# Multi-branch attention and gated mixing layer with top-4 mixture of experts

A Trainium2 kernel in raw Bass, and a series of changes to it. Each change is traced through the code, then its result is given.

The tensor, vector and scalar engines each walk the same list of steps from `schedule()`. Steps named in `ROTATING` are numbered jobs: the tensor engine fills `bank[n % 3]`, the consumer waits for `s_job` to reach `n + 1`, and it hands the bank back through `s_taken[n % 3]`. Before their loops, the vector and scalar engines normalise `mem_tok` together, passing `stat` columns back and forth through `s_ss`, `s_ms` and `s_rt`; the `xn` step does the same for `x1`. The sync engine streams weight blocks through a four-slot ring and then the expert chunks, while the GPSIMD queue loads small constants and the caches. Ordering between engines is by explicit semaphores, and each group of loads has its own.

## The inputs

The reference program's inputs, by name, type and shape:

~~~text
x_prompt: float32 [1, 256, 1024]
x_sample: float32 [8, 1, 1024]
cache_win0_kv: float32 [1, 8, 128, 2, 4, 64]
cache_win1_kv: float32 [1, 8, 512, 2, 4, 64]
cache_win2_kv: float32 [1, 8, 2048, 2, 4, 64]
cache_mem_kv: float32 [1, 8, 256, 2, 4, 128]
mem_prompt: float32 [1, 256, 1024]
rel_bias: float32 [32, 12]
norm_mix: float32 [1, 1024]
norm_mem: float32 [1, 1024]
w_in: float32 [1, 1024, 6912]
ln_v_g: float32 [1, 512]
ln_v_b: float32 [1, 512]
w_spatial: float32 [1, 4, 128, 128]
b_spatial: float32 [1, 4, 128]
w_mem_kv: float32 [1, 1024, 1024]
w_branch_a: float32 [1, 512, 1024]
w_branch_b: float32 [1, 256, 1024]
w_branch_c: float32 [1, 512, 1024]
w_out: float32 [1, 1024, 1024]
norm_ffn: float32 [1, 1024]
w_router: float32 [1, 1024, 32]
b_router: float32 [1, 32]
w_gate_up: float32 [1, 32, 1024, 2048]
b_gate_up: float32 [1, 32, 2048]
w_down: float32 [1, 32, 1024, 1024]
b_down: float32 [1, 32, 1024]
norm_final: float32 [1024]
~~~

## The kernel

This version passes the check below. Parts that the changes do not touch are left out, as marked.

~~~python
import math
from contextlib import ExitStack
import concourse.bass as bass
import numpy as np
from concourse import mybir
F32 = mybir.dt.float32
BF16 = mybir.dt.bfloat16
I32 = mybir.dt.int32
U32 = mybir.dt.uint32
ALU = mybir.AluOpType
ACT = mybir.ActivationFunctionType
AX = mybir.AxisListType
P = 128
D = 1024
KD = D // P
SEQ = 256
NS = 8
NT = SEQ + NS
TILES = ((0, 128), (128, 128), (256, NS))
PAIRS = ((128, 1), (512, 4), (2048, 16))
NG = len(PAIRS)
HPG = 4
NH = NG * HPG
HD = 64
BW = NH * HD
REL_BUCKETS = 32
REL_MAX_DIST = 2048
AG = 4
NM = 256
CH = 4
CD = 128
E = 32
TOPK = 4
EPS = 1e-6
NEG = -1e30
LIMIT = 7.0
ALPHA = 1.702
C_SCALE = 1.0 / math.sqrt(CD)
B_SCALE = 1.0 / math.sqrt(HD)
SLOTS = 64
PASSES = -(-NT // SLOTS)
CHUNKS = KD + KD // 2
USED = CHUNKS - 2
PAIRED = KD // 2
PARTS = 3
HANK = 384
QO, KO, VO, UO, ZO, CO, GO = 0, BW, 2 * BW, 3 * BW, 3 * BW + 512, 3 * BW + 1024, 3 * BW + 1536
def t5_bucket(dist):
    dist = np.maximum(np.asarray(dist), 0)
    exact = REL_BUCKETS // 2
    ratio = np.log(np.maximum(dist, exact) / exact) / math.log(REL_MAX_DIST / exact)
    large = np.minimum(exact + (ratio * (REL_BUCKETS - exact)).astype(np.int32), REL_BUCKETS - 1)
    return np.where(dist < exact, dist, large).astype(np.int32)
def shape_constants():
# ... lines 55 to 73 left out
    samp[t5_bucket(0), NG] = 1
    return {"square": c, "hankel": hank.reshape(REL_BUCKETS + 1, -1), "sample": samp.reshape(REL_BUCKETS, -1)}
def mixer_blocks(w_in, w_mem_kv, w_branch_a, w_branch_b, w_branch_c, w_out):
    def cols(w, a, b):
        return w[0, :, a:b].rearrange("(k p) c -> p k c", p=P)
    def whole(w, p):
        return w[0].rearrange("(k p) c -> p k c", p=p)
    out = [("memk", cols(w_mem_kv, 0, 512)), ("memv", cols(w_mem_kv, 512, 1024))]
    out += [("in0", cols(w_in, 0, 512)), ("in1", cols(w_in, 512, 1024)), ("in2", cols(w_in, 1024, 1536))]
    out += [("v0", cols(w_in, VO, VO + 512)), ("v1", cols(w_in, VO + 512, VO + 768))]
    out += [("qc", cols(w_in, CO, CO + 512)), ("zv", cols(w_in, ZO, ZO + 512)), ("zu", cols(w_in, UO, UO + 512))]
    for n, (i, w, p) in {"a": (0, w_branch_a, P), "c": (2, w_branch_c, P), "b": (1, w_branch_b, HD)}.items():
        g = GO + i * D
        out += [("g" + n + "0", cols(w_in, g, g + 512)), ("w" + n, whole(w, p)), ("g" + n + "1", cols(w_in, g + 512, g + D))]
    out += [("o0", cols(w_out, 0, 512)), ("o1", cols(w_out, 512, 1024))]
    return out
def schedule():
    s = [("vec",)] + [("memT", k) for k in range(KD)] + [("xn",)] + [("kc", h) for h in range(CH)] + [("xT", k) for k in range(KD)]
    s += [("vc", t) for t in range(2)] + [("kct", t) for t in range(2)]
    s += [("q", m) for m in range(6)] + [("rel", g) for g in range(NG)] + [("sbias",), ("wsp",)] + [("k", m) for m in range(6)]
    s += [("v", t, 0) for t in range(3)] + [("v", t, 1) for t in range(3)]
    s += [("kt", t, n) for t in range(3) for n in range(2)] + [("qc", m) for m in range(4)]
    s += [("qs", 0), ("qs", 1), ("qcs",), ("vts",), ("selfb",)]
    big = [("zv", t) for t in range(3)] + [("zu", m) for m in range(4)]
    for b in range(NS):
        if b == 3:
            s += [("norm_v",)]
        s += [("sk", b, 0), ("sk", b, 1), ("skc", b)]
        if b < len(big):
            s += [big[b]]
    s += [("vat",), ("sp", 0), ("sp", 1), ("sp", 2), ("sp", 3), ("slog",)]
    units = [("C", h, t) for t in range(2) for h in range(CH)] + [("B", h, t) for t in range(2) for h in range(HPG)]
    for n in range(len(units) + 2):
        if n < len(units):
            s += [("score", n, units[n])]
        if n < 16:
            s += [("p" if n % 2 == 0 else "g", "a", n // 2)]
        if 1 <= n <= len(units):
            s += [("turn", n - 1, units[n - 1])]
        if n >= 2:
            s += [("mix", n - 2, units[n - 2])]
        if n == 4:
            s += [("ssum",)]
    for b in range(NS):
        s += [("sv", b)]
    for br in "cb":
        if br == "b":
            s += [("bias",)]
        for m in range(KD):
            s += [("p", br, m), ("g", br, m)]
    s += [("wos", 0), ("wos", 1), ("wo", 0, 0), ("woz", 0), ("wo", 0, 1), ("woz", 1), ("scale", 0), ("hi", 2), ("hi", 0)]
    s += [("wo", 1, 0), ("xt", 2, 0), ("xt", 0, 0), ("rest", 2), ("wo", 1, 1), ("xt", 0, 1), ("xt", 1, 0), ("scale", 1), ("xt", 1, 1)]
    s += [("rest", 0), ("hi", 1), ("lo", 2), ("rt",), ("rest", 1), ("lg",), ("top",), ("lo", 0), ("lo", 1), ("pos",)]
    return s
ROTATING = {"vec", "wsp", "rel", "sbias", "memT", "kc", "xT", "vc", "kct", "q", "k", "v", "kt", "qc", "qs", "qcs", "vts",
            "selfb", "sk", "skc", "zv", "zu", "vat", "sp", "p", "g", "ssum", "sv", "wos", "wo", "woz", "xt", "rt", "lg", "pos"}
LAST_USE = {("kc", 3): 0, ("vc", 1): 1, ("q", 3): 2, ("k", 1): 3, ("k", 5): 4, ("v", 2, 0): 5, ("v", 2, 1): 6, ("qc", 3): 7,
# ... lines 131 to 137 left out
NORMED = {2: 0, 0: 1, 1: 2}
ROWS_DONE = {("wo", 0, 0): 1, ("woz", 0): 2, ("wo", 0, 1): 3, ("woz", 1): 4, ("wo", 1, 0): 5, ("wo", 1, 1): 6}
def build(nc, I, C, O):
# ... lines 141 to 146 left out
    with ExitStack() as ctx:
        def sb(name, shape, dt=F32):
            return ctx.enter_context(nc.sbuf_tensor(name, shape, dt))
        def sem(name):
            return ctx.enter_context(nc.semaphore(name))
# ... lines 152 to 154 left out
        def block_view(name, p=P):
            n = block_at[name] % 4
            k = blocks[block_at[name]][1].shape[1]
            c = blocks[block_at[name]][1].shape[2]
            return ring[0:p, n * 4096:n * 4096 + k * c].rearrange("p (k c) -> p k c", k=k)
        def chunk_slot(k):
            return k if k < 4 else 4 + (k - 2) % 8
        def chunk_view(k):
            n = chunk_slot(k)
            return weights_at[:, n * 2048:(n + 1) * 2048]
# ... lines 165 to 267 left out
        ones_b = sb("ones_b", [P, P], BF16)
        psum = ctx.enter_context(nc.psum_tensor("psum", [P, 8 * 512], F32))
        bank = [psum[:, n * 512:(n + 1) * 512] for n in range(4)]
        wide = [psum[:, (4 + 2 * n) * 512:(6 + 2 * n) * 512] for n in range(2)]
        p_h, p_hT, p_y, p_x = psum[:, 0:1024], psum[:, 1024:2048].rearrange("p (k s) -> p k s", k=KD), wide[0][:, 0:512], wide[0][:, 512:1024]
        p_a = [[psum[:, n * 512:n * 512 + NT] for n in pair_of] for pair_of in ((2, 3), (6, 7))]
        p_gT = wide[1][:, 0:NT]
        square_out = (wide[1], bT_all, wide[0])
        rel_rows = nc.dram_tensor("rel_rows", [NG, HPG, HANK], F32)
        s_sq, s_vecr, s_wsp, s_rel, s_sels, s_lnw, s_bsp, s_w00 = (sem("in_" + n) for n in (
            "square", "vectors", "wsp", "rel", "sample", "lnw", "bsp", "w00"))
        s_router_in, s_gfin_in, s_brow_in, s_grow_in = sem("in_router"), sem("in_gfin"), sem("in_brow"), sem("in_g_ffn_row")
        s_mem_in = [sem(f"in_mem{t}") for t in range(2)]
        s_x_in, s_xagain = sem("in_x"), sem("in_x_again")
        s_block_in = [sem(f"block_in{n}") for n in range(4)]
        s_chunk_in = [sem(f"chunk_in{n}") for n in range(CHUNKS)]
        s_used = sem("chunks_used")
        s_job = sem("job_done")
        s_taken = [sem(f"taken{n}") for n in range(3)]
        s_done = {n: sem("ready_" + n) for n in (
            "ones", "vec", "wspT", "rel_aug", "hrow", "sbias", "xn", "memn", "memT", "xT", "kcT", "kvc", "q", "k", "v", "ktok", "qc",
            "qs", "vts", "sdiag", "selfb", "sk", "va", "vraw", "uT", "aT", "sexp", "sprob", "parmax", "bs", "cs", "th", "merged",
            "masks", "posm", "bexp", "lgs")}
        s_hstore, s_hank, s_kv_in, s_kv_used, s_out = sem("hankel_stored"), sem("in_hankel"), sem("kv_in"), sem("kv_used"), sem("out")
        s_kvin = [sem(f"kv_in{n}") for n in range(2)]
        s_kvout, s_kvcout, s_vaout = sem("out_kv"), sem("out_memkv"), sem("out_chunk_v")
        s_copy = sem("out_shift")
        s_score, s_max, s_exp, s_prob, s_turned, s_pt, s_mixed, s_mixout = (sem("att_" + n) for n in (
            "scores", "max", "exp", "probs", "turned", "probs_t", "mixed", "out"))
        s_ss, s_ms, s_rt, s_rs = sem("sum_squares"), sem("mean_square"), sem("root"), sem("inv_root")
        s_tmax, s_texp = sem("top_shifted"), sem("top_exp")
        s_accout = sem("experts_summed")
        s_dve, s_act = sem("dve_step"), sem("act_step")
        s_p, s_pg, s_selb, s_gath, s_xf, s_gu, s_h, s_hturn, s_silu, s_actv, s_ytok, s_gturn, s_gT, s_scat, s_acc, s_y = (
            sem("moe_" + n) for n in ("select", "gated_select", "bias_select", "gathered", "x_rows", "gate_up", "h", "h_turned", "silu",
                                      "act", "y_tok", "g_turned", "gT", "scattered", "added", "y"))
        s_yzero, s_bdown = sem("y_tok_zeroed"), sem("in_b_down")
        s_bhi, s_bmid, s_bias, s_bres = (sem("bias_" + n) for n in ("high", "mid", "done", "rest"))
        s_xq, s_scale, s_xhi, s_xrest, s_xmid, s_xlo = (sem("rows_" + n) for n in ("gained", "scale", "high", "rest", "mid", "low"))
        s_acczero = sem("acc_zeroed")
        s_iota = sem("iota")
        s_finj, s_fin, s_finT = sem("final_turned"), sem("final_rows"), sem("final_added")
        def taken(eng, *s):
            eng.wait_ge(s_taken[job[s] % 3], job[s] // 3 + 1)
        block = ctx.enter_context(nc.Block())
        @block.sync
        def _(sp):
            with nc.allow_non_contiguous_dma(reason="small vectors"):
                for t in range(2):
                    sp.dma_start(mem_tok[:, t, :], I["mem_prompt"][0, t * P:(t + 1) * P, :]).then_inc(s_mem_in[t], 16)
                sp.dma_start(x1[:, 0:2, :], I["x_prompt"][0].rearrange("(t p) c -> p t c", p=P)).then_inc(s_x_in, 16)
                sp.dma_start(x1[0:NS, 2, :], I["x_sample"][:, 0, :]).then_inc(s_x_in, 16)
            copies = []
            for b in range(NS):
                copies.append((2, slice(b, b + 1)))
                if b == 3:
                    copies.append((1, slice(0, 4)))
            copies += [(1, slice(4, 8)), (0, slice(0, 8))]
            def shift(g, bs):
                w = PAIRS[g][0]
                src = caches[g][0, bs, 1:w].rearrange("b w a h c -> b (w a h c)")
                dst = O[6 + g][0, bs, 0:w - 1].rearrange("b w a h c -> b (w a h c)")
                sp.dma_start(dst, src).then_inc(s_copy, 16)
            for n, (name, src) in enumerate(blocks):
                if n >= 4:
                    sp.wait_ge(s_job, last_job[n - 4])
                sp.dma_start(block_view(name, src.shape[0]), src).then_inc(s_block_in[n % 4], 16)
                if 10 <= n and copies:
                    shift(*copies.pop(0))
                if name == "gc1":
                    sp.wait_ge(s_mixed, 2 * (CH + HPG))
                    sp.dma_start(x1[:, 0:2, :], I["x_prompt"][0].rearrange("(t p) c -> p t c", p=P)).then_inc(s_xagain, 16)
                    sp.dma_start(x1[0:NS, 2, :], I["x_sample"][:, 0, :]).then_inc(s_xagain, 16)
                    sp.wait_ge(s_kvcout, 16)
                    sp.dma_start(brow, I["b_gate_up"][0]).then_inc(s_brow_in, 16)
                    sp.dma_start(g_row, I["norm_ffn"].to_broadcast([P, D])).then_inc(s_grow_in, 16)
            for c in copies:
                shift(*c)
            def chunk(e, k):
                s = chunk_slot(k)
                if k < KD:
                    src = I["w_gate_up"][0, e, k * P:(k + 1) * P, :]
                    dst = chunk_view(k)
                else:
                    r = (k - KD) * 2 * P
                    src = I["w_down"][0, e, r:r + 2 * P, :].rearrange("(p j) c -> p j c", p=P)
                    dst = chunk_view(k).rearrange("p (j c) -> p j c", j=2)
                sp.dma_start(dst, src).then_inc(s_chunk_in[s], 16)
            def chunk_dyn(e, k):
                s = chunk_slot(k)
                if k < KD:
                    src = I["w_gate_up"][0, bass.ds(e, 1), k * P:(k + 1) * P, :].rearrange("e p c -> p (e c)")
                    dst = chunk_view(k)
                else:
                    r = (k - KD) * 2 * P
                    src = I["w_down"][0, bass.ds(e, 1), r:r + 2 * P, :].rearrange("e (p j) c -> p (e j) c", p=P)
                    dst = chunk_view(k).rearrange("p (j c) -> p j c", j=2)
                sp.dma_start(dst, src).then_inc(s_chunk_in[s], 16)
            for k in range(CHUNKS):
                if k < 4:
                    sp.wait_ge(s_mixed, 2 * (CH + HPG))
                    taken(sp, "sv", NS - 1)
                else:
                    sp.wait_ge(s_job, last_job[{6: 17, 8: 18, 10: 19, 4: 20}[chunk_slot(k) // 2 * 2]])
                chunk(0, k)
            def one_expert(n33, n32, e):
                for k in range(CHUNKS):
                    if k == CHUNKS - 1:
                        sp.wait_ge(s_y, n33 + 1)
                    elif k == KD - 1:
                        sp.wait_ge(s_gu, n32 * 2)
                    elif k < KD:
                        sp.wait_ge(s_used, n32 * USED + (k + 1 - USED))
                    else:
                        sp.wait_ge(s_used, n32 * USED + (k - USED))
                    chunk_dyn(e, k)
# ... lines 384 to 386 left out
            flag = sp.value_load(over[0:1, 0:1], min_val=0, max_val=NT)
            with sp.If(flag > SLOTS):
                with sp.Fori(1, PASSES) as ps:
                    with sp.Fori(0, E) as e:
                        one_expert(ps * (E + 1) + e, ps * E + e, e)
            sp.wait_ge(s_fin, 1)
            sp.dma_start(O[0][0, 0:P], x1[:, 0, :]).then_inc(s_out, 16)
            sp.wait_ge(s_fin, 2)
            sp.dma_start(O[0][0, P:2 * P], x1[:, 1, :]).then_inc(s_out, 16)
            sp.wait_ge(s_fin, 3)
            sp.dma_start(O[1][:, 0, :], x1[0:NS, 2, :]).then_inc(s_out, 16)
            sp.wait_ge(s_out, 48)
            sp.wait_ge(s_copy, 16 * 11)
        @block.gpsimd
        def _(pool):
            nc.gpsimd.iota(iota[:], [[1, SLOTS * PASSES]], base=1, channel_multiplier=0,
                           allow_small_or_imprecise_dtypes=True).then_inc(s_iota, 1)
            pool.wait_ge(s_x_in, 32)
            with nc.allow_non_contiguous_dma(reason="small vectors"):
                pool.dma_start(wsp[:], I["w_spatial"][0].rearrange("g i j -> i g j")).then_inc(s_wsp, 16)
                pool.dma_start(rel[0:REL_BUCKETS, :], I["rel_bias"]).then_inc(s_rel, 16)
                pool.dma_start(selh.rearrange("p g x -> p (g x)"), C["hankel"]).then_inc(s_rel, 16)
                pool.dma_start(sels.rearrange("p g x -> p (g x)"), C["sample"]).then_inc(s_sels, 16)
                pool.dma_start(lnw[:, 0, :], I["ln_v_g"].to_broadcast([P, 512])).then_inc(s_lnw, 16)
                pool.dma_start(lnw[:, 1, :], I["ln_v_b"].to_broadcast([P, 512])).then_inc(s_lnw, 16)
                pool.dma_start(bsp[:].rearrange("p g i -> p (g i)"),
                              I["b_spatial"].rearrange("d g i -> d (g i)").to_broadcast([P, AG * P])).then_inc(s_bsp, 16)
                pool.dma_start(w00[:], I["w_spatial"][:, :, 0, 0].to_broadcast([P, AG])).then_inc(s_w00, 16)
                pool.dma_start(wr[:], I["w_router"][0].rearrange("(k p) e -> p k e", p=P)).then_inc(s_router_in, 16)
                pool.dma_start(br[:], I["b_router"].to_broadcast([P, E])).then_inc(s_router_in, 16)
            taken(pool, "rel", NG - 1)
            pool.dma_start(rel_rows[:].rearrange("g h x -> h g x"), hrow).then_inc(s_hstore, 16)
            pool.wait_ge(s_hstore, 16)
            src = bass.AP(rel_rows, 0, [[1, P], [HANK, NH], [1, 2 * P]])
            taken(pool, "xT", KD - 1)
            pool.dma_start(hank, src).then_inc(s_hank, 16)
            def stream(n):
                b, a = n % NS, n // NS
                if n >= 2:
                    pool.wait_ge(s_kv_used, n - 1)
                for g, (w, dil) in enumerate(PAIRS):
                    src = caches[g][0, b, :, a].rearrange("(j r) h c -> j r (h c)", r=dil)[:, 0, :]
                    pool.dma_start(kv_b[n % 2][:, g, :], src).then_inc(s_kvin[n % 2], 16)
                src = I["cache_mem_kv"][0, b, :, a].rearrange("(t p) h c -> p t (h c)", p=P)
                pool.dma_start(kv_c[n % 2], src).then_inc(s_kvin[n % 2], 16)
# ... lines 432 to 463 left out
        def _(pe):
            def mm(out, lhsT, rhs, start=True, stop=True, **kw):
                return nc.tensor.matmul(out, lhsT, rhs, start=start, stop=stop, **kw)
            def turn(out, in_, n):
                return nc.tensor.transpose(out, in_, ident[0:n, 0:n])
            landed = set()
            def weights(name):
                n = block_at[name]
                if name not in landed:
                    pe.wait_ge(s_block_in[n % 4], 16 * (n // 4 + 1))
                    landed.add(name)
                return block_view(name, blocks[n][1].shape[0])
            def wide_tile(out, w, m, rhs, kn=KD):
                for k in range(kn):
                    last = mm(out, w[:, k, m * P:(m + 1) * P], rhs[:, k, :], k == 0, k == kn - 1)
                return last
            def row_tile(out, lhs, w, t, n):
                t0, tn = TILES[t]
                for k in range(KD):
                    last = mm(out[0:tn, 0:n], lhs[:, k, t0:t0 + tn], w[:, k, 0:n], k == 0, k == KD - 1)
                return last
            pe.wait_ge(s_sq, 16)
            pe.wait_ge(s_done["ones"], 2)
            for s in steps:
# ... lines 488 to 493 left out
                if kind == "vec":
                    pe.wait_ge(s_vecr, 48)
                    last = turn(o[:, 0:3 * KD], vecr[:], 3 * KD)
                elif kind == "wsp":
                    pe.wait_ge(s_wsp, 16)
                    for g in range(AG):
                        last = turn(o[:, g * P:(g + 1) * P], wsp[:, g, :], P)
                elif kind == "rel":
                    g, = a
                    pe.wait_ge(s_rel, 32)
                    last = mm(o[0:HPG, 0:HANK], rel[:, g * HPG:(g + 1) * HPG], selh[:, g, :])
                elif kind == "sbias":
                    pe.wait_ge(s_sels, 16)
                    for g in range(NG):
                        h4 = slice(g * HPG, (g + 1) * HPG)
# ... lines 509 to 515 left out
                elif kind == "xT":
                    k, = a
                    pe.wait_ge(s_done["xn"], 1)
                    for t, (t0, tn) in enumerate(TILES):
                        last = turn(o[:, t0:t0 + tn], x1[0:tn, t, k * P:(k + 1) * P], tn)
# ... lines 521 to 582 left out
                elif kind == "p":
                    br_, m = a
                    if br_ == "a":
                        pe.wait_ge(s_done["aT"], 1 + AG)
                        last = wide_tile(o[:, 0:NT], weights("wa"), m, uT, AG)
                    elif br_ == "c":
                        taken(pe, "sv", NS - 1)
                        pe.wait_ge(s_mixout, 2 * (CH + HPG))
                        last = wide_tile(o[:, 0:NT], weights("wc"), m, qcT, CH)
                    else:
# ... lines 593 to 680 left out
                elif kind == "rt":
                    pe.wait_ge(s_router_in, 32)
                    for x in (("xt", 2, 0), ("xt", 0, 0), ("xt", 0, 1), ("xt", 1, 0), ("xt", 1, 1)):
                        taken(pe, *x)
# ... lines 685 to 701 left out
            def gather(count):
                pe.wait_ge(s_p, count)
                for k in range(KD):
                    ks, out = slice(k * P, (k + 1) * P), p_x[:, k * SLOTS:(k + 1) * SLOTS]
                    for t in range(2):
                        for n in range(PARTS):
                            mm(out, xparts[:, n, t, ks], sel_p[:, t, :], t + n == 0, False)
                    last = mm(out, xparts[0:PARTS * E, 0, 2, ks], sel_p[0:PARTS * E, 2, :], False, True)
                last.then_inc(s_gath, 1)
            def scatter(n33, j):
                if j >= 2:
                    pe.wait_ge(s_acc, n33 * KD + 2 * (j - 1))
                cs = slice(j * P, (j + 1) * P)
                mm(p_a[j % 2][0], y_upper[:, cs], gT[0:SLOTS, :])
                mm(p_a[j % 2][1], y_lower[:, cs], gT[SLOTS:2 * SLOTS, :]).then_inc(s_scat, 1)
            def turn_gates():
                for t, (t0, tn) in enumerate(TILES):
                    last = turn(p_gT[:, t0:t0 + tn], sel_g[0:tn, t, :], tn)
                last.then_inc(s_gturn, 1)
            def column_pair(out, stationary, left, right, first, final):
                mm(out[0:SLOTS], stationary, left, first, final, skip_group_check=True)
                return mm(out[SLOTS:2 * SLOTS], stationary, right, first, final, skip_group_check=True)
# ... lines 724 to 799 left out
        def _(dve):
            done = [0]
            def seq(ins):
                done[0] += 1
                ins.then_inc(s_dve, 1)
                dve.wait_ge(s_dve, done[0])
            def rms_scale(r, n, count):
                dve.wait_ge(s_ss, count)
                nc.vector.tensor_scalar(r, r, 1.0 / n, EPS, ALU.mult, ALU.add).then_inc(s_ms, 1)
            V = nc.vector
            V.memset(ones[:], 1.0).then_inc(s_done["ones"], 1)
            seq(V.memset(stat[:], 1.0))
            V.memset(rel[REL_BUCKETS:REL_BUCKETS + 1, :], 1.0).then_inc(s_done["ones"], 1)
            rms_scale(stat[:, 0:2], D, 2)
            dve.wait_ge(s_rt, 1)
            seq(V.reciprocal(stat[:, 0:2], stat[:, 0:2]))
            for t in range(2):
                ins = V.tensor_scalar(mem_tok[:, t, :], mem_tok[:, t, :], stat[:, t:t + 1], None, ALU.mult)
                if t == 0:
                    seq(ins)
            ins.then_inc(s_done["memn"], 1)
            for s in steps:
                kind, a = s[0], s[1:]
                if kind in ROTATING:
                    n = job[s]
                    o = bank[n % 3]
                    free = s_taken[n % 3]
                    def ready(n=n):
                        dve.wait_ge(s_job, n + 1)
                    def own(n=n):
                        dve.wait_ge(s_taken[n % 3], n // 3 + 1)
                if kind == "vec":
                    ready()
                    V.tensor_copy(vec[:], o[:, 0:3 * KD]).then_inc(free, 1)
                    own()
                elif kind == "wsp":
                    ready()
                    V.tensor_tensor(wspT[:], o.rearrange("p (g i) -> p g i", g=AG),
                                        triu.unsqueeze(1).to_broadcast([P, AG, P]), ALU.mult).then_inc(free, 1)
                elif kind == "sbias":
                    ready()
                    V.tensor_copy(sbias[:], o[:, 0:2 * NH]).then_inc(free, 1)
                    own()
                elif kind == "memT":
                    k, = a
                    ready()
                    V.tensor_scalar(memT[:, k, :], o[:, 0:NM], g_mem[:, k:k + 1], None, ALU.mult).then_inc(free, 1)
                elif kind == "xn":
                    rms_scale(stat[:, 2:5], D, 5)
                    dve.wait_ge(s_rt, 2)
                    seq(V.reciprocal(stat[:, 2:5], stat[:, 2:5]))
                    for t, (_, tn) in enumerate(TILES):
                        ins = V.tensor_scalar(x1[0:tn, t, :], x1[0:tn, t, :], stat[0:tn, 2 + t:3 + t], None, ALU.mult)
                        if t < 2:
                            seq(ins)
                    ins.then_inc(s_done["xn"], 1)
                elif kind == "xT":
                    k, = a
                    ready()
                    V.tensor_scalar(hT[:, k, :], o[:, 0:NT], g_mix[:, k:k + 1], None, ALU.mult).then_inc(free, 1)
                elif kind == "q":
                    ready()
                    V.tensor_scalar(qT[:, a[0], :], o[:, 0:NT], B_SCALE, None, ALU.mult).then_inc(free, 1)
                elif kind == "kt":
                    t, n2 = a
                    tn = TILES[t][1]
                    ready()
                    V.tensor_copy(k_tok[0:tn, t, n2 * 384:(n2 + 1) * 384], o[0:tn, 0:384]).then_inc(free, 1)
# ... lines 868 to 907 left out
                elif kind == "norm_v":
# ... lines 909 to 913 left out
                    dve.sem_inc(s_ms, 1)
                    dve.wait_ge(s_rt, 3)
                    seq(V.reciprocal(stat[:, 8:11], stat[:, 8:11]))
                    dve.wait_ge(s_lnw, 32)
                    for t, (_, tn) in enumerate(TILES):
                        v = va[0:tn, t, :]
# ... lines 920 to 923 left out
                elif kind == "vat":
                    dve.wait_ge(s_bsp, 16)
                    dve.wait_ge(s_w00, 16)
                    taken(dve, "zu", AG - 1)
                    ready()
                    t3 = tmp[0][:, 0:AG * NS].rearrange("p (g b) -> p g b", g=AG)
                    V.tensor_tensor(t3, o[:, 0:AG * NS].rearrange("p (g b) -> p g b", g=AG),
                                        w00[:].unsqueeze(2).to_broadcast([P, AG, NS]), ALU.mult).then_inc(free, 1)
                    own()
                    seq(V.tensor_tensor(t3, t3, bsp[:, :, 0:1].to_broadcast([P, AG, NS]), ALU.add))
                    V.tensor_tensor(uT[:, :, SEQ:NT], uT[:, :, SEQ:NT], t3, ALU.mult).then_inc(s_done["aT"], 1)
                elif kind == "sp":
# ... lines 936 to 938 left out
                    V.tensor_tensor(t2, o[:, 0:SEQ].rearrange("p (t i) -> p t i", t=2),
                                        bsp[:, g, :].unsqueeze(1).to_broadcast([P, 2, P]), ALU.add).then_inc(free, 1)
                    own()
                    seq(V.tensor_tensor(uT[:, g, 0:SEQ], uT[:, g, 0:SEQ], tmp[1][:, 0:SEQ], ALU.mult))
# ... lines 943 to 964 left out
                elif kind == "ssum":
                    ready()
                    seq(V.tensor_tensor(smax[:, 0:NS * NH], o[:, 0:NS * NH], sself[:], ALU.add))
                    V.tensor_copy(smax[:, NS * NH:], o[:, NS * NH:NS * (NH + 2 * CH)]).then_inc(free, 1)
                    own()
                    t3 = stot[:, 0:NS * HPG].rearrange("p (b h) -> p b h", b=NS)
# ... lines 971 to 984 left out
                elif kind == "sv":
                    b, = a
                    ready()
                    seq(V.tensor_tensor(bT[:, :, SEQ + b:SEQ + b + 1], o[0:HD, 0:HPG].unsqueeze(2), vself[:, :, b:b + 1], ALU.add))
                    V.tensor_copy(qcT[:, :, SEQ + b:SEQ + b + 1], o[:, HPG:HPG + CH].unsqueeze(2)).then_inc(free, 1)
                    dve.sem_inc(s_kv_used, 1)
                elif kind == "score":
# ... lines 992 to 994 left out
                    if what == "C":
                        seq(V.tensor_reduce(m, wide[0][:, 0:NM], AX.X, ALU.max))
                        V.tensor_scalar(m, m, -C_SCALE, None, ALU.mult).then_inc(s_max, 1)
                    else:
                        nk = (t + 1) * P
                        src = wide[0][:, 0:768].rearrange("p (g k) -> p g k", g=NG)[:, :, 0:nk]
                        seq(V.tensor_reduce(m, src, AX.XY, ALU.max))
                        V.tensor_scalar(m, m, -1.0, None, ALU.mult).then_inc(s_max, 1)
                    dve.wait_ge(s_exp, n2 + 1)
                    r = stat[:, 18 + n2 % 2:19 + n2 % 2]
# ... lines 1005 to 1007 left out
                    else:
                        pv = probs[n2 % 2].rearrange("p (g k) -> p g k", g=NG)[:, :, 0:(t + 1) * P]
                    V.tensor_scalar(pv, pv, r, None, ALU.mult).then_inc(s_prob, 1)
                elif kind == "mix":
                    n2, (what, h, t) = a
# ... lines 1013 to 1018 left out
                elif kind == "g":
# ... lines 1020 to 1026 left out
                    if br_ == "a":
                        if m == 0:
                            taken(dve, "kct", 1)
                        V.tensor_scalar(merged[:, m, :], tmp[i % 2], 0.5, None, ALU.mult).then_inc(s_done["merged"], 1)
                    else:
                        seq(V.scalar_tensor_tensor(merged[:, m, :], tmp[i % 2], 0.5, merged[:, m, :], ALU.mult, ALU.add))
                        dve.sem_inc(s_done["merged"], 1)
                elif kind in ("wo", "woz"):
                    t, n2 = a if kind == "wo" else (2, a[0])
                    tn = TILES[t][1]
                    cs = slice(n2 * 512, (n2 + 1) * 512)
                    dve.wait_ge(s_xagain, 32)
                    dve.wait_ge(s_grow_in, 16)
                    ready()
                    V.tensor_tensor(x1[0:tn, t, cs], x1[0:tn, t, cs], o[0:tn, :], ALU.add).then_inc(free, 1)
                    own()
                    V.tensor_tensor(xr[0:tn, t, cs], x1[0:tn, t, cs], g_row[0:tn, cs], ALU.mult).then_inc(s_xq, 1)
                elif kind == "xt":
                    t, n2 = a
# ... lines 1046 to 1050 left out
                elif kind == "scale":
# ... lines 1052 to 1054 left out
                    seq(V.tensor_tensor(stat[:, cs], stat[:, cs.start + 8:cs.stop + 8], stat[:, cs.start + 11:cs.stop + 11], ALU.add))
                    V.tensor_scalar(stat[:, cs], stat[:, cs], 1.0 / D, EPS, ALU.mult, ALU.add).then_inc(s_ms, 1)
                    dve.wait_ge(s_rt, 4 + g)
                    V.reciprocal(stat[:, cs], stat[:, cs]).then_inc(s_scale, 1)
                elif kind == "rest":
                    t, = a
# ... lines 1061 to 1083 left out
                elif kind == "lg":
                    ready()
                    dve.wait_ge(s_router_in, 32)
                    dve.wait_ge(s_scale, 2)
                    for t, (_, tn) in enumerate(TILES):
                        ins = V.scalar_tensor_tensor(lg[0:tn, t, :], o[0:tn, t * E:(t + 1) * E], stat[0:tn, 24 + NORMED[t]:25 + NORMED[t]],
                                                     br[0:tn, :], ALU.mult, ALU.add)
                        if t < 2:
                            seq(ins)
                    ins.then_inc(free, 1)
                    own()
                elif kind == "top":
# ... lines 1096 to 1111 left out
            def count_over():
                n = job[("pos",)]
                seq(V.tensor_reduce(most, bank[n % 3][0:1, 3 * E:4 * E], AX.X, ALU.max))
                V.tensor_copy(over[:], most).then_inc(s_taken[n % 3], 1)
                dve.wait_ge(s_taken[n % 3], n // 3 + 1)
                dve.sem_inc(s_done["posm"], 1)
            def gate_weights():
                dve.wait_ge(s_texp, 1)
                seq(V.tensor_tensor(gw, ex, msk, ALU.mult))
                seq(V.tensor_reduce(gsum, gw, AX.X, ALU.add))
                seq(V.reciprocal(gsum, gsum))
                seq(V.tensor_tensor(gw, gw, gsum.unsqueeze(2).to_broadcast([P, 3, E]), ALU.mult))
                seq(V.tensor_scalar(gws[:], gw, 1.0 / ALPHA, None, ALU.mult))
                seq(V.memset(sel_b, 0.0))
                gate_slots = sel_g.rearrange("p t (a z e) -> p t a z e", a=2, z=2)
                seq(V.memset(sel_g, 0.0))
                V.tensor_copy(gate_slots[:, :, :, 0, :], gw.unsqueeze(2).to_broadcast([P, 3, 2, E])).then_inc(s_pg, 1)
            def select_p(b, e):
                first = iota[:, b * SLOTS:(b + 1) * SLOTS] if isinstance(b, int) else iota[:, bass.ds(b * SLOTS, SLOTS)]
                place = posm[:, :, e:e + 1] if isinstance(e, int) else posm[:, :, bass.ds(e, 1)]
                V.tensor_tensor(sel_p, first.unsqueeze(1).to_broadcast([P, 3, SLOTS]), place.to_broadcast([P, 3, SLOTS]),
                                ALU.is_equal).then_inc(s_p, 1)
            def add_up(n33, j):
                dve.wait_ge(s_scat, n33 * PAIRED + (j + 1))
                for c, part in ((j, 0), (PAIRED + j, 1)):
                    V.tensor_tensor(acc[:, c, :], p_a[j % 2][part], acc[:, c, :], ALU.add).then_inc(s_acc, 1)
# ... lines 1138 to 1178 left out
            for t, (_, tn) in enumerate(TILES):
                dve.wait_ge(s_finj, t + 1)
                V.tensor_tensor(x1[0:tn, t, :], x1[0:tn, t, :], wide[t % 2][0:tn, :], ALU.add).then_inc(s_finT, 1)
            rms_scale(stat[:, 28:31], D, 14)
            dve.wait_ge(s_rt, 6)
            seq(V.reciprocal(stat[:, 28:31], stat[:, 28:31]))
            dve.wait_ge(s_gfin_in, 16)
            for t, (_, tn) in enumerate(TILES):
                V.scalar_tensor_tensor(x1[0:tn, t, :], x1[0:tn, t, :], stat[0:tn, 28 + t:29 + t], gfin[0:tn, :], ALU.mult,
                                       ALU.mult).then_inc(s_fin, 1)
        @block.scalar
        def _(act):
            A = nc.scalar
            done = [0]
            def seq(ins):
                done[0] += 1
                ins.then_inc(s_act, 1)
                act.wait_ge(s_act, done[0])
            with nc.allow_non_contiguous_dma(reason="small vectors"):
                act.dma_start(sq[:], C["square"]).then_inc(s_sq, 16)
                for n, name in enumerate(("norm_mix", "norm_mem", "norm_ffn")):
                    act.dma_start(vecr[n * KD:(n + 1) * KD, :], I[name][0].rearrange("(k p) -> k p", p=P)).then_inc(s_vecr, 16)
            def squares(dst, src, junk):
                A.activation(junk, src, ACT.Square, accum_out=dst).then_inc(s_ss, 1)
            junk = merged[:, :, :].rearrange("p a b -> p (a b)")
            act.wait_ge(s_dve, 1)
            A.activation(stat[:, 39:40], stat[:, 39:40], ACT.Sqrt)
            for t in range(2):
                act.wait_ge(s_mem_in[t], 16)
                squares(stat[:, t:t + 1], mem_tok[:, t, :], junk[:, t * D:(t + 1) * D])
            act.wait_ge(s_ms, 1)
            A.activation(stat[:, 0:2], stat[:, 0:2], ACT.Sqrt).then_inc(s_rt, 1)
            act.wait_ge(s_x_in, 32)
            junk2 = qk[:, :, :].rearrange("p a b -> p (a b)")
            for t, (_, tn) in enumerate(TILES):
                squares(stat[0:tn, 2 + t:3 + t], x1[0:tn, t, :], junk2[0:tn, t * D:(t + 1) * D])
            for s in steps:
                kind, a = s[0], s[1:]
                if kind in ROTATING:
                    n = job[s]
                    o = bank[n % 3]
                    free = s_taken[n % 3]
                    def take(out, in_, name, n=n, free=free):
                        act.wait_ge(s_job, n + 1)
                        A.copy(out, in_).then_inc(free, 1)
                if kind == "xn":
                    act.wait_ge(s_ms, 2)
                    A.activation(stat[:, 2:5], stat[:, 2:5], ACT.Sqrt).then_inc(s_rt, 1)
                elif kind == "rel":
                    take(hrow[:, a[0], :], o[0:HPG, 0:HANK], "hrow")
                elif kind == "kc":
                    take(kcT[:, a[0], :], o[:, 0:NM], "kcT")
                elif kind == "vc":
                    take(kvc[:, a[0], 512:1024], o, "kvc")
                elif kind == "kct":
                    take(kvc[:, a[0], 0:512], o, "kvc")
                elif kind == "k":
                    take(kT[:, a[0], :], o[:, 0:NT], "k")
                elif kind == "v":
                    t, n2 = a
                    tn, w = TILES[t][1], (512, 256)[n2]
                    take(v_tok[0:tn, t, n2 * 512:n2 * 512 + w], o[0:tn, 0:w], "v")
                elif kind == "zv":
# ... lines 1242 to 1248 left out
                elif kind == "norm_v":
                    act.wait_ge(s_ms, 3)
                    A.activation(stat[:, 8:11], stat[:, 8:11], ACT.Sqrt).then_inc(s_rt, 1)
                elif kind == "slog":
                    act.wait_ge(s_done["lgs"], 2)
# ... lines 1254 to 1299 left out
                elif kind == "scale":
                    g, = a
                    cs = slice(24, 26) if g == 0 else slice(26, 27)
                    act.wait_ge(s_ms, 4 + g)
                    A.activation(stat[:, cs], stat[:, cs], ACT.Sqrt).then_inc(s_rt, 1)
                elif kind == "hi":
                    t, = a
# ... lines 1307 to 1332 left out
            def take_x(n33):
                act.wait_ge(s_gath, n33 + 1)
                A.copy(xg, p_x.rearrange("p (k s) -> p k s", k=KD)).then_inc(s_xf, 1)
            def take_gates(n32):
                act.wait_ge(s_gturn, n32 + 1)
                A.copy(gT, p_gT).then_inc(s_gT, 1)
# ... lines 1339 to 1360 left out
            for t, (_, tn) in enumerate(TILES):
                act.wait_ge(s_finT, t + 1)
                squares(stat[0:tn, 28 + t:29 + t], x1[0:tn, t, :], xr[0:tn, t, :])
            act.wait_ge(s_ms, 6)
            A.activation(stat[:, 28:31], stat[:, 28:31], ACT.Sqrt).then_inc(s_rt, 1)
_INS = ["x_prompt", "x_sample", "cache_win0_kv", "cache_win1_kv", "cache_win2_kv", "cache_mem_kv", "mem_prompt", "rel_bias", "norm_mix",
        "norm_mem", "w_in", "ln_v_g", "ln_v_b", "w_spatial", "b_spatial", "w_mem_kv", "w_branch_a", "w_branch_b", "w_branch_c", "w_out",
        "norm_ffn", "w_router", "b_router", "w_gate_up", "b_gate_up", "w_down", "b_down", "norm_final"]
_OUTS = [(1, SEQ, D), (NS, 1, D), (1, 1, 128, 2, HPG, HD), (1, 1, 256, 2, HPG, HD), (1, 1, 256, 2, HPG, HD), (1, 1, NM, 2, CH, CD),
         (1, NS, 128, 2, HPG, HD), (1, NS, 512, 2, HPG, HD), (1, NS, 2048, 2, HPG, HD), (1, NS, 1, AG, 128)]
def kernel(**inputs):
# ... lines 1372 to 1375 left out
    for name in _INS:
        a = np.ascontiguousarray(inputs[name])
        arrays[f"in_{name}"] = a
        ins[name] = nc.dram_tensor(f"in_{name}", a.shape, mybir.dt.from_np(a.dtype), kind="ExternalInput").ap()
    for name, a in shape_constants().items():
        arrays[f"const_{name}"] = a
        consts[name] = nc.dram_tensor(f"const_{name}", a.shape, F32, kind="ExternalInput").ap()
    outs = [nc.dram_tensor(f"out_{i}", shape, F32, kind="ExternalOutput").ap() for i, shape in enumerate(_OUTS)]
# ... lines 1384 to 1387 left out
~~~

## The check

Each version is built for the chip and then run in the instruction-level simulator with its race detector on. The run must end, and the outputs must be finite and agree with the reference within bounds. A version can fail by a data race (a PSUM bank conflict among them), a semaphore race, a deadlock, NaN or inf, wrong values, a read of memory that it has not written, or a refusal by the build. The simulator fills memory that was never written with NaN and refuses most reads of bytes that still belong to an earlier tile.

## Change 1, to the kernel above

~~~diff
--- before.py
+++ after.py
@@ -277,8 +277,7 @@
         s_sq, s_vecr, s_wsp, s_rel, s_sels, s_lnw, s_bsp, s_w00 = (sem("in_" + n) for n in (
             "square", "vectors", "wsp", "rel", "sample", "lnw", "bsp", "w00"))
         s_router_in, s_gfin_in, s_brow_in, s_grow_in = sem("in_router"), sem("in_gfin"), sem("in_brow"), sem("in_g_ffn_row")
-        s_mem_in = [sem(f"in_mem{t}") for t in range(2)]
-        s_x_in, s_xagain = sem("in_x"), sem("in_x_again")
+        s_mem_in, s_x_in, s_xagain = sem("in_mem"), sem("in_x"), sem("in_x_again")
         s_block_in = [sem(f"block_in{n}") for n in range(4)]
         s_chunk_in = [sem(f"chunk_in{n}") for n in range(CHUNKS)]
         s_used = sem("chunks_used")
@@ -314,7 +313,7 @@
         def _(sp):
             with nc.allow_non_contiguous_dma(reason="small vectors"):
                 for t in range(2):
-                    sp.dma_start(mem_tok[:, t, :], I["mem_prompt"][0, t * P:(t + 1) * P, :]).then_inc(s_mem_in[t], 16)
+                    sp.dma_start(mem_tok[:, t, :], I["mem_prompt"][0, t * P:(t + 1) * P, :]).then_inc(s_mem_in, 16)
                 sp.dma_start(x1[:, 0:2, :], I["x_prompt"][0].rearrange("(t p) c -> p t c", p=P)).then_inc(s_x_in, 16)
                 sp.dma_start(x1[0:NS, 2, :], I["x_sample"][:, 0, :]).then_inc(s_x_in, 16)
             copies = []
@@ -1204,7 +1203,7 @@
             act.wait_ge(s_dve, 1)
             A.activation(stat[:, 39:40], stat[:, 39:40], ACT.Sqrt)
             for t in range(2):
-                act.wait_ge(s_mem_in[t], 16)
+                act.wait_ge(s_mem_in, 16 * (t + 1))
                 squares(stat[:, t:t + 1], mem_tok[:, t, :], junk[:, t * D:(t + 1) * D])
             act.wait_ge(s_ms, 1)
             A.activation(stat[:, 0:2], stat[:, 0:2], ACT.Sqrt).then_inc(s_rt, 1)
~~~

This replaces the two semaphores of the `mem_tok` loads by one `s_mem_in`, awaited at 16 and then at 32. Two things are to be checked: whether `s_mem_in` at 16 proves that all of `mem_tok[:, 0, :]` has landed when `squares` reads it, and whether every later access of `mem_tok` is ordered behind both loads.

The sync engine issues both `mem_tok` loads back to back, each with `.then_inc(s_mem_in, 16)`, and nothing between them waits. Each load covers 128 partitions, so by the Trainium skill's page "DMA: Bandwidth & Descriptors" it is spread over 16 engines, and each engine adds 1 when its own share has landed. The engines finish independently.

The count of 16 is thus not tied to the first load. Eight engines that have finished both shares give 8 × 2 = 16 while the other eight have given 0. With 8 partitions per engine, 64 partitions of `mem_tok[:, 0, :]` may still be missing when `act.wait_ge(s_mem_in, 16 * (t + 1))` passes for `t` = 0. The first `squares` then reads bytes that have not landed, and a chip can do this too.

The second wait, at 32, needs all increments of both loads and is exact. The vector engine scales `mem_tok` only behind `s_ss` at 2, hence after both `squares` and that wait. Later accesses are ordered; the wait at 16 is a semaphore race.

Verdict: it fails with a semaphore race.

Result: the version failed with a semaphore race.

~~~text
SemaphoreRace: Activation (I-3715) waits for semaphore $112 in_mem >= 16, which can be met by SP (I-52) (incremented it to 16) and also by SP (I-53) (incremented it to 32): on hardware the wait may pass after either.
~~~

## Change 2, to the kernel above

~~~diff
--- before.py
+++ after.py
@@ -332,6 +332,11 @@
                 if n >= 4:
                     sp.wait_ge(s_job, last_job[n - 4])
                 sp.dma_start(block_view(name, src.shape[0]), src).then_inc(s_block_in[n % 4], 16)
+                if n == 0:
+                    sp.wait_ge(s_vecr, 48)
+                    sp.wait_ge(s_wsp, 16)
+                    sp.wait_ge(s_rel, 32)
+                    sp.wait_ge(s_sels, 16)
                 if 10 <= n and copies:
                     shift(*copies.pop(0))
                 if name == "gc1":
~~~

This makes the sync engine wait, after it issues the first weight block, until the loads counted by `s_vecr`, `s_wsp`, `s_rel` and `s_sels` have landed. Two things are to be checked: whether those loads can all complete without anything the sync engine issues after these waits, and whether 48, 16, 32 and 16 match the increments the four semaphores receive.

The three loads of `vecr` are issued by the scalar engine at the top of its stream, before its first wait. The loads of `wsp`, `rel`, `selh` and `sels` are issued by the GPSIMD engine after `iota` and `pool.wait_ge(s_x_in, 32)`. That count comes from the two `x1` loads, 16 + 16, which the sync engine issues before it enters the block loop.

The new waits stand after the transfer of block 0, so everything these loads depend on has been issued by then. What the waits hold back is block 1 and all that follows on the sync engine, and none of the awaited loads needs a weight block. The sync engine is delayed but no circle closes.

`s_vecr` receives 3 × 16 = 48, `s_wsp` 16, `s_rel` 16 from `rel` and 16 from `selh`, and `s_sels` 16. Each wait asks for the full total, so no partial count can meet it. `wait_ge` takes nothing away, so the tensor engine's waits on the same semaphores are met as well.

Verdict: it passes the check.

Result: the version passed the check.

## Change 3, to the kernel above

~~~diff
--- before.py
+++ after.py
@@ -1198,6 +1198,17 @@
                 act.dma_start(sq[:], C["square"]).then_inc(s_sq, 16)
                 for n, name in enumerate(("norm_mix", "norm_mem", "norm_ffn")):
                     act.dma_start(vecr[n * KD:(n + 1) * KD, :], I[name][0].rearrange("(k p) -> k p", p=P)).then_inc(s_vecr, 16)
+                act.dma_start(wsp[:], I["w_spatial"][0].rearrange("g i j -> i g j")).then_inc(s_wsp, 16)
+                act.dma_start(rel[0:REL_BUCKETS, :], I["rel_bias"]).then_inc(s_rel, 16)
+                act.dma_start(selh.rearrange("p g x -> p (g x)"), C["hankel"]).then_inc(s_rel, 16)
+                act.dma_start(sels.rearrange("p g x -> p (g x)"), C["sample"]).then_inc(s_sels, 16)
+                act.dma_start(lnw[:, 0, :], I["ln_v_g"].to_broadcast([P, 512])).then_inc(s_lnw, 16)
+                act.dma_start(lnw[:, 1, :], I["ln_v_b"].to_broadcast([P, 512])).then_inc(s_lnw, 16)
+                act.dma_start(bsp[:].rearrange("p g i -> p (g i)"),
+                              I["b_spatial"].rearrange("d g i -> d (g i)").to_broadcast([P, AG * P])).then_inc(s_bsp, 16)
+                act.dma_start(w00[:], I["w_spatial"][:, :, 0, 0].to_broadcast([P, AG])).then_inc(s_w00, 16)
+                act.dma_start(wr[:], I["w_router"][0].rearrange("(k p) e -> p k e", p=P)).then_inc(s_router_in, 16)
+                act.dma_start(br[:], I["b_router"].to_broadcast([P, E])).then_inc(s_router_in, 16)
             def squares(dst, src, junk):
                 A.activation(junk, src, ACT.Square, accum_out=dst).then_inc(s_ss, 1)
             junk = merged[:, :, :].rearrange("p a b -> p (a b)")
~~~

This issues the ten small loads, from `wsp` to `br`, on the scalar queue as well, while the GPSIMD queue keeps issuing them. Two things are to be checked: whether the two writes of each buffer are ordered against each other, and whether waits such as `s_wsp` at 16 and `s_rel` at 32 mean that no write of the awaited buffers is still in flight.

The scalar engine issues its copy of the ten loads at the top of its stream, with no wait before them. The GPSIMD engine issues the same ten after `pool.wait_ge(s_x_in, 32)`, and that semaphore counts only the two `x1` loads. `wsp[:]` is the first of the ten destinations on both queues, and the second writer does not wait on `s_wsp` before it writes. The Trainium skill's page "DMA: Bandwidth & Descriptors" says that only an awaited completion semaphore orders two transfers, so both writes of `wsp` can be in flight together. That is a data race at the GPSIMD load of `wsp`.

Both writes carry the same source bytes, so this overlap alone would not harm a chip. The counts could. `s_wsp` now totals 32 and `s_rel` 64, while the tensor engine awaits 16 and 32. Eight engines done with both `wsp` transfers give 16 while the partitions of the other eight are still missing.

For these two semaphores the second fault shows at the `rel` and `wsp` steps, behind the six `q` steps in the list. The unordered writes of `wsp` come first.

Verdict: it fails with a data race.

Result: the version failed with a data race.

~~~text
RaceCondition: Single-core race (core 0)
WRITE(wsp) without proper synchronization with prior op WRITE(wsp) that updates in_wsp to 16, but this WRITE only waited on in_wsp >= 0. Both are SDMA packets (numbered per (queue, engine) ring, over the whole run, in the order their producers registered them): prior is packets on HWDGE queue of Activation (qActDynamicHW) engines 0,1,2,3,4,5,6,7,8,9,10,11,12,13,14,15 (#4 on engine 0); current is packets on SWDGE queue 0 (qPoolDynamic) engines 0,1,2,3,4,5,6,7,8,9,10,11,12,13,14,15 (#0 on engine 0): different DMA queues, and nothing but a waited semaphore orders packets across queues. Remedy: wa [cut]
[cut]
~~~
